# A change to a kernel

A Trainium2 kernel in Tile for eight cores. Each change is traced through the code before it is run; then its result is given, and at the end why.

## The inputs

From the reference program:

~~~python
D_MODEL = 1024
BATCH = 1
SEQ = 512
DEPTH = 1
N_HEADS_A = 8
HEAD_DIM = 64
WIDTH_A = N_HEADS_A * HEAD_DIM
KV_RANK = 128
IDX_HEADS = 8
IDX_DIM = 64
TOPK_MAX = 256
N_HEADS_B = 8
WIDTH_B = N_HEADS_B * HEAD_DIM
BLOCK_Q = 128
N_BUCKETS = 32
MAX_EXACT = N_BUCKETS // 2
MAX_DISTANCE = 128
ATTN_SCALE = HEAD_DIM ** -0.5
IDX_SCALE = (IDX_HEADS ** -0.5) * (IDX_DIM ** -0.5)
N_GROUPS = 4
EXPERTS_PER_GROUP = 8
N_EXPERTS = N_GROUPS * EXPERTS_PER_GROUP
D_EXPERT = 256
TOP_K_INNER = 2
PLE_DIM = 256
EPS = 1e-6
_COLS = [
    ("q_a", WIDTH_A),
    ("c_kv", KV_RANK),
    ("q_idx", IDX_HEADS * IDX_DIM),
    ("k_idx", IDX_DIM),
    ("w_idx", IDX_HEADS),
    ("qkv_b", 3 * WIDTH_B),
    ("gate_a", D_MODEL),
    ("gate_b", D_MODEL),
]
IN_COLS = sum(c for _, c in _COLS)
kernel_name = "hybrid_dsa_stickbreak_hmoe_block"
_drawn_inputs = setup_float32
def setup_float32(seed: int = 0) -> dict:
    key = jax.random.key(0)
    ks = jax.random.split(key, 24)
    f32 = jnp.float32
    def nrm(k, shape, fan_in):
        return jax.random.normal(k, shape, f32) * (fan_in ** -0.5)
    def gain(k, shape):
        return 1.0 + 0.05 * jax.random.normal(k, shape, f32)
    return {
        "x": jax.random.normal(ks[0], (BATCH, SEQ, D_MODEL), f32),
        "p": jax.random.normal(ks[1], (DEPTH, BATCH, SEQ, PLE_DIM), f32),
        "attn_norm": gain(ks[2], (DEPTH, D_MODEL)),
        "w_in": nrm(ks[3], (DEPTH, D_MODEL, IN_COLS), D_MODEL),
        "kv_norm": gain(ks[4], (DEPTH, KV_RANK)),
        "w_uk": nrm(ks[5], (DEPTH, N_HEADS_A, KV_RANK, HEAD_DIM), KV_RANK),
        "w_uv": nrm(ks[6], (DEPTH, N_HEADS_A, KV_RANK, HEAD_DIM), KV_RANK),
        "rel_bias": 0.5 * jax.random.normal(ks[7], (N_BUCKETS, N_HEADS_A), f32),
        "w_branch_a": nrm(ks[8], (DEPTH, WIDTH_A, D_MODEL), WIDTH_A),
        "w_branch_b": nrm(ks[9], (DEPTH, WIDTH_B, D_MODEL), WIDTH_B),
        "w_out": nrm(ks[10], (DEPTH, D_MODEL, D_MODEL), D_MODEL),
        "ffn_norm": gain(ks[11], (DEPTH, D_MODEL)),
        "w_r1": nrm(ks[12], (DEPTH, D_MODEL, N_GROUPS), D_MODEL),
        "b_r1": 0.01 * jax.random.normal(ks[13], (DEPTH, N_GROUPS), f32),
        "w_r2": nrm(ks[14], (DEPTH, N_GROUPS, D_MODEL, EXPERTS_PER_GROUP), D_MODEL),
        "b_r2": 0.01 * jax.random.normal(ks[15], (DEPTH, N_GROUPS, EXPERTS_PER_GROUP), f32),
        "w_gate": nrm(ks[16], (DEPTH, N_EXPERTS, D_MODEL, D_EXPERT), D_MODEL),
        "w_up": nrm(ks[17], (DEPTH, N_EXPERTS, D_MODEL, D_EXPERT), D_MODEL),
        "w_down": nrm(ks[18], (DEPTH, N_EXPERTS, D_EXPERT, D_MODEL), D_EXPERT),
        "ple_norm": gain(ks[19], (DEPTH, D_MODEL)),
        "w_ple_gate": nrm(ks[20], (DEPTH, D_MODEL, D_MODEL), D_MODEL),
        "w_ple": nrm(ks[21], (DEPTH, PLE_DIM, D_MODEL), PLE_DIM),
        "final_norm": gain(ks[22], (D_MODEL,)),
    }
def setup_float32(seed=0):
    import zlib
    import numpy as np
    out = dict(_drawn_inputs(seed))
    spreads = {}
    factors = {'kv_norm': 3.131, 'b_r1': 8.0, 'b_r2': 6.96, 'ple_norm': 18.36}
    for name, (base, spread) in spreads.items():
        noise = np.random.default_rng([zlib.crc32(name.encode()), seed]).standard_normal(out[name].shape)
        drawn = base * np.exp(spread * noise) if base else spread * noise
        out[name] = jnp.asarray(drawn.astype(out[name].dtype))
    for name, factor in factors.items():
        out[name] = (out[name] * factor).astype(out[name].dtype)
    return out
def setup_inputs():
    return {k: jnp.asarray(v).astype(jnp.bfloat16) for k, v in setup_float32(0).items()}
~~~

## The kernel

This version passes the check below.

~~~python
import math
import ml_dtypes
import numpy as np
import concourse.bass as bass
from concourse import mybir
from concourse.bass import AP
F32, BF, F16 = mybir.dt.float32, mybir.dt.bfloat16, mybir.dt.float16
ALU, ACTF, AX = mybir.AluOpType, mybir.ActivationFunctionType, mybir.AxisListType
CHIP = [list(range(8))]
EPS = 1e-6
BIG = 1e30
def D(name, ap):
    pass
class Exchanges:
    def __init__(self, tc, bufs, stream):
        self.names = list(bufs)
        self.ctx = tc.collective(replica_groups=CHIP, shared_outs=list(bufs.values()), sems=len(bufs), stream=stream)
        self.cc = self.ctx.__enter__()
    def _send(self, name, dst, src, **pattern):
        sem = self.cc.sems[self.names.index(name)]
        inc = self.cc.remote_dma_broadcast_einops(dst, src, remote_sem=sem, **pattern)
        self.cc.wait_inc(sem, inc, acquire=[dst])
    def gather(self, name, dst, src, pattern="R p f -> S p R f"):
        self._send(name, dst, src, repeat=pattern)
    def scatter(self, name, dst, src):
        self._send(name, dst, src, rearrange="R P S F -> S P R F")
    def close(self):
        self.ctx.__exit__(None, None, None)
def input_shard_spec():
    return {}
def _bucket(d):
    if d < 16:
        return max(d, 0)
    return min(31, 16 + int(math.log(d / 16) / math.log(8.0) * 16 + 1e-9))
SHARE = {}
for _group in (
    "wbb wpg", "wac wd", "wg wple", "hta ym", "h2a yall", "rel3 xT", "kta selT0", "rw x1", "widx yr",
    "hl x3", "az0 xm", "az1 sg3", "sp0 ple", "qt ybm", "qlo yam", "kb h2", "qb y", "s1 junk4", "hh x3g", "wuk h3", "cta th0",
    "ct th1", "cmask pT3", "sp1 hid0", "rel2 hid1", "vt pT2", "wqkv oe0", "sgo xp", "wba sel", "wout xg", "ukt selT1",
):
    for _name in _group.split():
        SHARE[_name] = _group.split()[0]
class Packer:
    def __init__(self):
        self.cols, self.at, self.n = [], {}, 0
    def add(self, name, a):
        full = np.zeros((128, a.shape[1]), np.float32)
        full[: a.shape[0]] = a
        self.at[name] = (self.n, a.shape[1])
        self.cols.append(full)
        self.n += a.shape[1]
    def array(self, dtype):
        return np.concatenate(self.cols, 1).astype(dtype)
def _tables():
    p = np.arange(128)
    ce, cb, cf = Packer(), Packer(), Packer()
    ce.add("ident", np.eye(128))
    cb.add("negtri", -(p[:, None] >= p[None, :]).astype(np.float32))
    cb.add("negone", -np.ones((128, 128)))
    for i in (1, 2, 3):
        for seg in (0, 1):
            if i == 1 and seg == 1:
                continue
            m = np.zeros((128, 128))
            for j in range(16):
                m[64 * seg + 16 * (i - 1) + j, 8 * j + np.arange(8)] = 1
            cb.add("rsel%d%d" % (i, seg), m)
    cb.add("iota64", np.tile(np.arange(64) + 1, (128, 1)))
    q = p % 64
    cb.add("tri64", (q[:, None] < q[None, :]).astype(np.float32))
    cb.add("one64", np.ones((128, 128)))
    cf.add("neghalf", -0.5 * np.ones((128, 8)))
    cf.add("ident32", np.eye(128))
    cf.add("jmask", (p[:, None] % 16 == np.arange(16)[None, :]).astype(np.float32))
    cf.add("bi", (q[:, None] // 16 == np.arange(4)[None, :]).astype(np.float32))
    cf.add("ones", np.ones((128, 128)))
    cf.add("pair", (q[:, None] == q[None, :]).astype(np.float32))
    key = np.arange(256)
    cm = np.full((8, 112, 256), -BIG, np.float32)
    neg0 = np.zeros((8, 128, 128), np.float32)
    for c in range(8):
        for i in (1, 2, 3):
            for seg in (0, 1):
                if i == 1 and seg == 1:
                    continue
                for j in range(16):
                    k = key + 256 * seg
                    cm[c, 64 * seg + 16 * (i - 1) + j] = np.where(k <= 128 * i + 16 * c + j, -1e-30 * k, -BIG)
        neg0[c] = np.where(np.arange(128)[None, :] <= 16 * c + p[:, None] // 8, 0.0, -BIG)
    oh = np.zeros((32, 384), np.float32)
    for v in range(384):
        d = 256 - v
        if d >= 0:
            oh[_bucket(d), v] += 1
            oh[31, v] -= 1
    return ce, cb, cf, cm, neg0, oh
def kernel(tc, ins, outs):
    nc = tc.nc
    out = outs[0]
    pool = tc.sbuf_pool(name="sb", bufs=1)
    psum = tc.psum_pool(name="ps", bufs=1)
    with pool as sb, psum as pp, tc.manual_schedule():
        _body(tc, nc, ins, out, sb, pp)
def _body(tc, nc, ins, out, sb, pp):
    V, S, G, T, SP = nc.vector, nc.scalar, nc.gpsimd, nc.tensor, nc.sync
    def st(name, shape, dt=BF):
        return sb.tile(shape, dt, name=name, tag=SHARE.get(name, name))
    def pt(bank, name, shape, dt=F32):
        return pp.tile(shape, dt, name=name, tag="bank%d" % bank)
    def mm(o, l, r, start=True, stop=True):
        T.matmul(o, lhsT=l, rhs=r, start=start, stop=stop)
    BFN = ml_dtypes.bfloat16
    ce_, cb_, cf_, cm_, neg0_, oh_ = _tables()
    cet = nc.inline_tensor(ce_.array(BFN), name="ce_table")
    cbt = nc.inline_tensor(cb_.array(BFN), name="cb_table")
    cft = nc.inline_tensor(cf_.array(np.float32), name="cf_table")
    cmt = nc.inline_tensor(cm_.reshape(896, 256), name="cm_table")
    ngt = nc.inline_tensor(neg0_.reshape(1024, 128).astype(BFN), name="neg0_table")
    oht = nc.inline_tensor(oh_.astype(BFN), name="oh_table")
    ce = st("ce", [128, ce_.n])
    cb = st("cb", [128, cb_.n])
    cf = st("cf", [128, cf_.n], F32)
    def B(name, p0=0, p1=128):
        pk, tile_ = (ce_, ce) if name in ce_.at else (cb_, cb)
        a, n = pk.at[name]
        return tile_[p0:p1, a : a + n]
    n1 = cf_.at["pair"][0]
    def C(name, p0=0, p1=128):
        a, n = cf_.at[name]
        return cf[p0:p1, a : a + n]
    zz = st("zz", [128, 512])
    V.memset(zz[:], 0.0)
    def warm(n, bank=7, cols=512):
        w = pt(bank, "warm", [128, 512])
        for _ in range(n):
            mm(w[:, 0:cols], zz[:, 0:128], zz[:, 0:cols])
    def zero(bank):
        mm(bank, zz[:, 0:128], zz[:, 0 : bank.shape[1]], True, False)
    def flat(ap):
        return ap.rearrange("p a b -> p (a b)")
    kta = st("kta", [128, 8, 64], F32)
    hta = st("hta", [128, 8, 8, 64])
    cta = st("cta", [128, 8, 64])
    obx = st("obx", [64, 8, 64])
    sgx = st("sgx", [128, 16, 64], F16)
    h2a = st("h2a", [128, 2, 8, 256])
    ca = st("ca", [128, 8, 4], F32)
    early = Exchanges(tc, {
        "kta": kta[:], "hta": hta[:], "cta": cta[:], "obx": obx[:], "sgx": sgx[:], "h2a0": h2a[:, 0], "ca": ca[:], "h2a1": h2a[:, 1],
    }, "early")
    S.preload_act_table_set("natural_log_exp_and_others")
    x = ins["x"][0]
    xo = x.rearrange("(i c j) d -> c i j d", i=4, c=8)
    win = ins["w_in"][0].rearrange("(k p) n -> p k n", p=128)
    SP.dma_start(out=ce[:], in_=cet[:])
    gn = st("gn", [8, 2, 128])
    S.dma_start(out=gn[:, 0], in_=ins["attn_norm"][0].rearrange("(k p) -> k p", p=128))
    SP.dma_start(out=cf[:, 0:n1], in_=cft[:, 0:n1])
    widx = st("widx", [128, 8, 584])
    SP.dma_start(out=widx[:, :, 512:584], in_=win[:, :, 1152:1224])
    pid = SP.partition_id()
    pidS = S.partition_id()
    x2 = st("x2", [64, 1024])
    for i in range(4):
        e, pe = (SP, pid) if i % 2 == 0 else (S, pidS)
        e.dma_start(out=x2[16 * i : 16 * i + 16], in_=xo[bass.ds(pe, 1), i].rearrange("o j d -> (o j) d"))
    cmask = st("cmask", [112, 256], F32)
    SP.dma_start(out=cmask[:], in_=cmt[bass.ds(pid * 112, 112)])
    for q in range(4):
        SP.dma_start(out=widx[:, 2 * q : 2 * q + 2, 0:512], in_=win[:, 2 * q : 2 * q + 2, 640:1152])
    SP.dma_start(out=cf[:, n1:], in_=cft[:, n1:])
    rb = st("rb", [32, 8])
    SP.dma_start(out=rb[:], in_=ins["rel_bias"][:])
    SP.dma_start(out=gn[:, 1], in_=ins["ffn_norm"][0].rearrange("(k p) -> k p", p=128))
    oh = st("oh", [32, 272])
    SP.dma_start(out=oh[:], in_=oht[:, bass.ds(pid * -16 + 112, 272)])
    wqkv = st("wqkv", [128, 8, 3, 64])
    def load_qkv(s):
        SP.dma_start(out=wqkv[:, :, s], in_=win[:, :, bass.ds(pid * 64 + (1224 + 512 * s), 64)])
    load_qkv(0)
    def tick(dst):
        V.tensor_copy(out=dst, in_=zz[0:1, 0:1])
    def after(dst, src):
        G.tensor_copy(out=dst, in_=src)
    def power(dst):
        a, _ = cf_.at["neghalf"]
        G.tensor_tensor(out=dst, in0=dst, in1=cf[0 : dst.shape[0], a : a + dst.shape[1]], op=ALU.pow)
    def rstd(dst, src, n):
        V.tensor_scalar(out=dst, in0=src, scalar1=1.0 / n, scalar2=EPS, op0=ALU.mult, op1=ALU.add)
        power(dst)
    rw = st("rw", [128, 3, 240], F32)
    G.memset(rw[:], 0.0)
    warm(10)
    gcol = st("gcol", [128, 2, 8], F32)
    pg = pt(0, "pg", [128, 8], BF)
    T.transpose(out=pg[:], in_=gn[:, 0], identity=B("ident", 0, 8)[:, 0:8])
    V.tensor_copy(out=gcol[:, 0], in_=pg[:])
    hg = st("hg", [128, 8, 64], F32)
    hl = st("hl", [128, 8, 2, 64])
    px = pt(1, "px", [128, 8, 64], BF)
    for k in range(8):
        T.transpose(out=px[:, k], in_=x2[:, 128 * k : 128 * k + 128], identity=B("ident", 0, 64)[:, 0:64])
    psc = pt(6, "psc", [112, 256])
    mm(psc[:], C("ident32", 0, 112)[:, 0:112], cmask[:], True, False)
    warm(1)
    ss2 = st("ss2", [64, 1], F32)
    junk = st("junk", [64, 1024])
    S.activation(out=junk[:], in_=x2[:], func=ACTF.Square, accum_out=ss2[:])
    for hf in range(2):
        ks = slice(4 * hf, 4 * hf + 4)
        V.tensor_tensor(out=hg[:, ks], in0=px[:, ks], in1=gcol[:, 0, ks].unsqueeze(2).to_broadcast([128, 4, 64]), op=ALU.mult)
    r2 = st("r2", [64, 1], F32)
    rstd(r2[:], ss2[:], 1024)
    for hf in range(2):
        ks = slice(4 * hf, 4 * hf + 4)
        S.copy(out=hl[:, ks, 0], in_=hg[:, ks])
        V.tensor_tensor(out=hl[:, ks, 1], in0=hg[:, ks], in1=hl[:, ks, 0], op=ALU.subtract)
    pk = pt(2, "pk", [128, 2, 64])
    pw8 = pt(3, "pw8", [128, 8])
    for k in range(8):
        for e in range(2):
            mm(pk[64 * e : 64 * e + 64], widx[:, k, 512:576], hl[:, k], k == 0, k == 7)
    rdg = st("rdg", [64, 64], F32)
    V.tensor_scalar(out=rdg[:], in0=C("ident32", 0, 64)[:, 0:64], scalar1=r2[:], scalar2=None, op0=ALU.mult)
    prb = pt(5, "prb", [128, 64])
    mm(prb[:], C("ones", 0, 64), rdg[:])
    rbc = st("rbc", [128, 64], F32)
    S.copy(out=rbc[:], in_=prb[:])
    ks2 = st("ks2", [128, 2, 64], F32)
    V.tensor_tensor(out=ks2[:], in0=pk[:], in1=rbc[:].unsqueeze(1).to_broadcast([128, 2, 64]), op=ALU.mult)
    kto = st("kto", [128, 64], F32)
    V.tensor_tensor(out=kto[:], in0=ks2[:, 0], in1=ks2[:, 1], op=ALU.add)
    early.gather("kta", kta[:], kto[:])
    hh = st("hh", [128, 8, 64])
    V.tensor_tensor(out=hh[:], in0=hg[:], in1=rbc[:].unsqueeze(1).to_broadcast([128, 8, 64]), op=ALU.mult)
    early.gather("hta", hta[:], hh[:], "R p k f -> S p R k f")
    bs = st("bs", [8, 272])
    bd = nc.dram_tensor("bias_rows", [128, 288], BF)
    tb = st("tb", [128, 256])
    pq = pt(4, "pq", [128, 4, 2, 64])
    zero(pq[:].rearrange("p m s t -> p (m s t)"))
    def project_q(k):
        for m in range(4):
            mm(pq[:, m], widx[:, k, 128 * m : 128 * m + 128], hl[:, k], False, k == 7 and m == 3)
    project_q(0)
    project_q(1)
    for k in range(2, 8):
        project_q(k)
    for k in range(8):
        mm(pw8[:], flat(hl[:, k]), widx[:, k, 576:584], k == 0, k == 7)
    qlo = st("qlo", [128, 4, 64], F32)
    S.copy(out=qlo[:], in_=pq[:, :, 1])
    G.tensor_copy(out=wqkv[0:1, 0, 1, 0:1], in_=hh[0:1, 0, 0:1])
    load_qkv(1)
    load_qkv(2)
    wac = st("wac", [128, 8, 640])
    for q in range(4):
        SP.dma_start(out=wac[:, 2 * q : 2 * q + 2], in_=win[:, 2 * q : 2 * q + 2, 0:640])
    wg = st("wg", [128, 8, 256])
    SP.dma_start(out=wg[:], in_=win[:, :, bass.ds(pid * 256 + 2760, 256)])
    gkv = st("gkv", [64, 128])
    SP.dma_start(out=gkv[:], in_=ins["kv_norm"][0:1].to_broadcast([64, 128]))
    SP.dma_start(out=cb[:], in_=cbt[:])
    qt = st("qt", [128, 4, 4, 16], F32)
    V.tensor_tensor(
        out=qt[:].rearrange("p i m j -> p m i j"),
        in0=pq[:, :, 0].rearrange("p m (i j) -> p m i j", i=4),
        in1=qlo[:].rearrange("p m (i j) -> p m i j", i=4),
        op=ALU.add,
    )
    ktv = kta[:].rearrange("p r (i j) -> p i r j", i=4)
    segs = [(1, 0, 256), (2, 0, 256), (2, 1, 128), (3, 0, 256), (3, 1, 256)]
    rels = {}
    def relu_scores(i):
        w = 128 * (i + 1)
        pr = pt(3 - i, "pr", [128, w])
        for e in range(2):
            h = slice(64 * e, 64 * e + 64)
            mm(pr[h], flat(qt[h, i]), ktv[h, 0 : i + 1])
        rels[i] = st("rel%d" % i, [128, w], F32)
        S.activation(out=rels[i][:], in_=pr[:], func=ACTF.Relu)
    relu_scores(3)
    w8 = st("w8", [128, 8], F32)
    V.tensor_copy(out=w8[:], in_=pw8[:])
    aw = st("aw", [128, 2, 4, 16], F32)
    for e in range(2):
        V.tensor_tensor(
            out=aw[:, e],
            in0=w8[:].rearrange("p (m e) -> p e m", e=2)[:, e].unsqueeze(2).to_broadcast([128, 4, 16]),
            in1=C("jmask").unsqueeze(1).to_broadcast([128, 4, 16]),
            op=ALU.mult,
        )
    relu_scores(2)
    pw = pt(3, "pw", [128, 4])
    mm(pw[:], aw[:].rearrange("p e m j -> p (e m j)"), C("bi"))
    whj = st("whj", [128, 4], F32)
    V.tensor_copy(out=whj[:], in_=pw[:])
    for i in (3, 2, 1):
        V.tensor_scalar(out=rw[:, i - 1, 112:128], in0=C("jmask"), scalar1=whj[:, i : i + 1], scalar2=None, op0=ALU.mult)
    relu_scores(1)
    for i in (3, 2, 1):
        for _, seg, sw in [s for s in segs if s[0] == i]:
            o = 112 - (64 * seg + 16 * (i - 1))
            mm(psc[:, 0:sw], rw[:, i - 1, o : o + 112], rels[i][:, 256 * seg : 256 * seg + sw], False, i == 1)
    s0 = st("s0", [112, 256], F32)
    pb = pt(5, "pb", [8, 272])
    mm(pb[:], rb[:], oh[:])
    S.copy(out=s0[:], in_=psc[:])
    S.copy(out=bs[:], in_=pb[:])
    SP.dma_start(out=AP(bd, 0, [[288, 8], [8 * 288 + 1, 16], [1, 272]]), in_=bs[:].unsqueeze(1).to_broadcast([8, 16, 272]))
    D("s0", s0[:])
    s1 = st("s1", [112, 256], F32)
    top = st("top", [112, 128], F32)
    def topk(a, b, hooks={}):
        for r in range(a, b):
            src = psc if r == 0 else s1
            V.max(out=top[:, 8 * r : 8 * r + 8], in_=src[:])
            if r < 15:
                V.match_replace(out=s1[:], in_to_replace=top[:, 8 * r : 8 * r + 8], in_values=src[:], imm_value=-3e38)
            for dst in hooks.get(r, ()):
                tick(dst)
    wuk = st("wuk", [128, 8, 64])
    wuv = st("wuv", [128, 8, 64])
    wbb = st("wbb", [64, 8, 1024])
    wba = st("wba", [128, 4, 1024])
    wout = st("wout", [128, 8, 1024])
    xr = st("xr", [128, 512])
    neg0 = st("neg0", [128, 128])
    r1n = st("r1n", [8, 128, 4])
    r2n = st("r2n", [32, 128, 8])
    brt = st("brt", [128, 36])
    brn = st("brn", [128, 32])
    gbc = st("gbc", [128, 3, 512])
    pown = st("pown", [64, 256])
    wbv = ins["w_branch_b"][0].rearrange("(h d) n -> d h n", d=64)
    wav = ins["w_branch_a"][0].rearrange("(m p) n -> p m n", p=128)
    wov = ins["w_out"][0].rearrange("(k p) n -> p k n", p=128)
    thr = st("thr", [128, 1], F32)
    V.memset(thr[:], 0.0)
    topk(0, 16, {
        2: [xr[0:1, 0:1], wuk[0:1, 0, 0:1]],
        3: [wuv[0:1, 0, 0:1], wbb[0:1, 0, 0:1]],
        5: [wbb[0:1, 4, 0:1]],
        8: [wba[0:1, 0, 0:1]],
        10: [wba[0:1, 2, 0:1]],
    })
    def small_loads():
        SP.dma_start(out=r1n[:], in_=ins["w_r1"][0].rearrange("(k p) g -> k p g", p=128))
        for g in range(4):
            SP.dma_start(out=r2n[8 * g : 8 * g + 8], in_=ins["w_r2"][0, g].rearrange("(k p) e -> k p e", p=128))
        SP.dma_start(out=neg0[:], in_=ngt[bass.ds(pid * 128, 128)])
        SP.dma_start(out=brt[:, 0:4], in_=ins["b_r1"][0:1].to_broadcast([128, 4]))
        SP.dma_start(out=brn[:], in_=ins["b_r2"].rearrange("o g e -> o (g e)").to_broadcast([128, 32]))
    for n in range(2):
        SP.dma_start(out=xr[64 * n : 64 * n + 64], in_=x2[:, 512 * n : 512 * n + 512])
    SP.dma_start(out=wuk[:], in_=ins["w_uk"][0].rearrange("h c d -> c h d"))
    SP.dma_start(out=wuv[:], in_=ins["w_uv"][0].rearrange("h c d -> c h d"))
    SP.dma_start(out=tb[:], in_=AP(bd, 16, [[288, 128], [1, 256]]))
    for q in range(2):
        if q:
            small_loads()
        SP.dma_start(out=wbb[:, 4 * q : 4 * q + 4], in_=wbv[:, 4 * q : 4 * q + 4])
    po_ = ins["p"][0, 0].rearrange("(i c j) d -> c i j d", i=4, c=8)
    for i in range(4):
        SP.dma_start(out=pown[16 * i : 16 * i + 16], in_=po_[bass.ds(pid, 1), i].rearrange("o j d -> (o j) d"))
    for q in range(2):
        SP.dma_start(out=wba[:, 2 * q : 2 * q + 2], in_=wav[:, 2 * q : 2 * q + 2])
    def load_out(q):
        tick(wout[0:1, 2 * q, 0:1])
        SP.dma_start(out=wout[:, 2 * q : 2 * q + 2], in_=wov[:, 2 * q : 2 * q + 2])
    wgu = st("wgu", [128, 4, 8, 512])
    def load_gu(g, s, half=None, on=None):
        src = ins[("w_gate", "w_up")[s]][0].rearrange("(g c) (k p) f -> c g p k f", c=8, p=128)
        for hf in (0, 1) if half is None else (half,):
            ks = slice(4 * hf, 4 * hf + 4)
            first = wgu[0:1, g, 4 * hf, 256 * s : 256 * s + 1]
            if on is None:
                tick(first)
            else:
                after(first, on)
            SP.dma_start(out=wgu[:, g, ks, 256 * s : 256 * s + 256], in_=src[bass.ds(pid, 1), g, :, ks].rearrange("o p k f -> (o p) k f"))
    hn = hta[:].rearrange("p r k (i j) -> p k i r j", i=4)
    pqk = pt(0, "pqk", [128, 512])
    for k in range(8):
        mm(pqk[:], flat(wqkv[:, k, 0:2]), hn[:, k], k == 0, k == 7)
    pv = pt(1, "pv", [64, 512])
    def project_v(a, b):
        for k in range(a, b):
            mm(pv[:], wqkv[:, k, 2], hn[:, k], k == 0, k == 7)
    qb = st("qb", [64, 512])
    kb = st("kb", [64, 512])
    S.mul(out=qb[:], in_=pqk[0:64], mul=0.125)
    S.copy(out=kb[:], in_=pqk[64:128])
    project_v(0, 5)
    pz, azt, spt, at = {}, {}, {}, {}
    for j in (3, 2, 1, 0):
        pz[j] = pt((6, 4, 3, 2)[j], "z%d" % j, [128, 512 - 128 * j])
        mm(pz[j][:], kb[:, 128 * j : 128 * j + 128], qb[:, 128 * j : 512], True, True)
        azt[j] = st("az%d" % j, [128, 512 - 128 * j], F32)
        spt[j] = st("sp%d" % j, [128, 2, 512 - 128 * j])
    pc = pt(7, "pc", [64, 128])
    for k in range(8):
        mm(pc[:], hh[:, k], wac[:, k, 512:640], k == 0, k == 7)
    project_v(5, 8)
    pgas = []
    def gate_columns(s):
        pgas.append(pt((0, 5)[s], "pga", [128, 8, 64]))
        for k in range(8):
            mm(pgas[s][:], wg[:, k, 128 * s : 128 * s + 128], hta[:, :, k], k == 0, k == 7)
    gate_columns(0)
    def sp_abs(j):
        S.activation(out=azt[j][:], in_=pz[j][:], func=ACTF.Abs)
    def sp_relu(j):
        S.activation(out=spt[j][:, 0], in_=pz[j][:], func=ACTF.Relu)
    def sp_exp(j):
        S.activation(out=azt[j][:], in_=azt[j][:], func=ACTF.Exp, scale=-1.0)
    def sp_ln(j):
        S.activation(out=spt[j][:, 1], in_=azt[j][:], func=ACTF.Ln, bias=1.0)
        G.affine_select(
            out=spt[j][:, :, 0:128], in_=spt[j][:, :, 0:128], pattern=[[0, 2], [1, 128]], compare_op=ALU.is_gt, fill=0.0, base=0,
            channel_multiplier=-1,
        )
    def cum(j, blocks=None):
        for j2 in blocks or range(3, j - 1, -1):
            o = 128 * (j2 - j)
            for s in range(2):
                T.matmul(
                    pz[j][:, o:], lhsT=B("negtri") if j2 == j else B("negone"), rhs=spt[j2][:, s], start=False,
                    stop=j2 == j and s == 1, skip_group_check=True,
                )
    def sp_out(j):
        at[j] = st("a%d" % j, [128, 512 - 128 * j])
        S.activation(out=at[j][:], in_=pz[j][:], func=ACTF.Exp)
        G.affine_select(
            out=at[j][:, 0:128], in_=at[j][:, 0:128], pattern=[[1, 128]], compare_op=ALU.is_gt, fill=0.0, base=0, channel_multiplier=-1
        )
    ssc = st("ssc", [64, 1], F32)
    junk3 = st("junk3", [64, 128])
    rc = st("rc", [64, 1], F32)
    cn0 = st("cn0", [64, 128], F32)
    cn = st("cn", [64, 128])
    cto = st("cto", [128, 64])
    pct = pt(7, "pct", [128, 64], BF)
    sp_abs(3)
    sp_abs(2)
    sp_exp(3)
    sp_relu(3)
    S.activation(out=junk3[:], in_=pc[:], func=ACTF.Square, accum_out=ssc[:])
    G.tensor_scalar(out=rc[:], in0=ssc[:], scalar1=1.0 / 128, scalar2=EPS, op0=ALU.mult, op1=ALU.add)
    power(rc[:])
    sp_ln(3)
    sp_exp(2)
    sp_relu(2)
    S.activation(out=cn0[:], in_=pc[:], func=ACTF.Copy, scale=rc[:])
    G.tensor_tensor(out=cn[:], in0=cn0[:], in1=gkv[:], op=ALU.mult)
    sp_ln(2)
    vt = st("vt", [64, 512])
    S.copy(out=vt[:], in_=pv[:])
    sp_abs(1)
    sp_exp(1)
    T.transpose(out=pct[:], in_=cn[:], identity=B("ident", 0, 64)[:, 0:64])
    S.copy(out=cto[:], in_=pct[:])
    early.gather("cta", cta[:], cto[:])
    pqa = pt(5, "pqa", [128, 4, 64])
    for m in range(4):
        for k in range(8):
            mm(pqa[:, m], wac[:, k, 128 * m : 128 * m + 128], hh[:, k], k == 0, k == 7)
    sp_relu(1)
    sp_ln(1)
    qat = st("qat", [128, 4, 64])
    S.copy(out=qat[:], in_=pqa[:])
    puk = pt(7, "puk", [128, 4, 128], BF)
    for m in range(4):
        T.transpose(out=puk[:, m], in_=flat(wuk[:, 2 * m : 2 * m + 2]), identity=B("ident"))
    pvt = pt(1, "pvt", [128, 4, 64], BF)
    for i in range(4):
        T.transpose(out=pvt[:, i], in_=vt[:, 128 * i : 128 * i + 128], identity=B("ident", 0, 64)[:, 0:64])
    sp_abs(0)
    sp_exp(0)
    sp_relu(0)
    sp_ln(0)
    for j in (3, 2, 1):
        cum(j)
    cum(0, (3, 2, 1))
    ct = st("ct", [128, 4, 8, 16])
    G.tensor_copy(out=ct[:], in_=cta[:].rearrange("p r (i j) -> p i r j", i=4))
    ukt = st("ukt", [128, 4, 128])
    S.copy(out=ukt[:], in_=puk[:])
    vb = st("vb", [128, 4, 64])
    S.copy(out=vb[:], in_=pvt[:])
    sp_out(3)
    sp_out(2)
    cum(0, (0,))
    pabs = []
    for e in range(2):
        pab = pt((2, 3)[e], "pab", [128, 4, 64])
        for m in range(4):
            mm(pab[:, m], ukt[64 * e : 64 * e + 64, m], qat[64 * e : 64 * e + 64, m])
        pabs.append(pab)
    pcn = pt(7, "pcn", [128, 4, 128], BF)
    for i in range(4):
        T.transpose(out=pcn[:, i], in_=flat(ct[:, i]), identity=B("ident"))
    sp_out(1)
    sp_out(0)
    qab = st("qab", [128, 4, 16, 8])
    for e in range(2):
        S.mul(
            out=qab[:].rearrange("p i j (m e) -> p e i m j", e=2)[:, e],
            in_=pabs[e][:].rearrange("p m (i j) -> p i m j", i=4),
            mul=0.125,
        )
    pls = {}
    def logits(i):
        w = 128 * (i + 1)
        pl = pt((2, 3, 6, 4)[i], "pl%d" % i, [128, w])
        mm(pl[:], flat(qab[:, i]), ct[:, 0 : i + 1].rearrange("p i r j -> p (i r j)"), True, False)
        if i == 0:
            mm(pl[:], B("ident"), tb[:, 128:256], False, False)
            mm(pl[:], B("ident"), neg0[:], False, True)
        else:
            mm(pl[:, w - 256 : w], B("ident"), tb[:], False, False)
        pls[i] = pl
    def masked(i):
        mine = [s for s in segs if s[0] == i]
        for n, (_, seg, sw) in enumerate(mine):
            mm(pls[i][:, 256 * seg : 256 * seg + sw], B("rsel%d%d" % (i, seg), 0, 112), negm[:, 0:sw], False, n == len(mine) - 1)
    prs, sms, nms = {}, {}, {}
    def rowmax(i):
        nms[i] = st("nm%d" % i, [128, 1], F32)
        V.tensor_reduce(out=nms[i][:], in_=pls[i][:], axis=AX.X, op=ALU.max, negate=True)
    def expo(i):
        w = 128 * (i + 1)
        prs[i] = st("p%d" % i, [128, w])
        sms[i] = st("sm%d" % i, [128, 1], F32)
        S.activation(out=prs[i][:], in_=pls[i][:], func=ACTF.Exp, bias=nms[i][:], accum_out=sms[i][:])
    ot = st("ot", [128, 8, 4, 16])
    ptrs, pTs, pots = {}, {}, {}
    def norm(i):
        V.reciprocal(out=sms[i][:], in_=sms[i][:])
        V.tensor_scalar(out=prs[i][:], in0=prs[i][:], scalar1=sms[i][:], scalar2=None, op0=ALU.mult)
    def trans(i):
        if i % 2:
            ptrs[i] = pt((0, 6, 0, 4)[i], "ptr", [128, 7, 128], BF)
        else:
            ptrs[i] = ptrs[i + 1]
        for b in range(i + 1):
            T.transpose(out=ptrs[i][:, b + (0 if i % 2 else i + 2)], in_=prs[i][:, 128 * b : 128 * b + 128], identity=B("ident"))
    def evict(i, copy):
        pTs[i] = st("pT%d" % i, [128, i + 1, 128])
        o = 0 if i % 2 else i + 2
        copy(out=pTs[i][:], in_=ptrs[i][:, o : o + i + 1])
    def values(i):
        if i % 2:
            pots[i // 2] = pt((2, 3)[i // 2], "pot", [128, 2, 16, 8])
        pot = pots[i // 2][:, i % 2]
        for b in range(i + 1):
            mm(flat(pot), cnat[:, b], pTs[i][:, b], b == 0, b == i)
    po = pt(1, "po", [64, 512])
    for j in range(4):
        mm(po[:, 128 * j :], vb[:, j], at[j][:], j == 0, j == 3)
    for i in (3, 2, 1, 0):
        logits(i)
    obs = st("obs", [64, 8, 4, 16])
    S.copy(out=obs[:], in_=po[:].rearrange("p (i c j) -> p c i j", i=4, c=8))
    D("obs", obs[:])
    early.scatter("obx", obx[:], obs[:].rearrange("p c i j -> p c (i j)"))
    cnat = st("cnat", [128, 4, 128])
    S.copy(out=cnat[:], in_=pcn[:])
    pto = pt(7, "pto", [128, 2, 64], BF)
    for k in range(2):
        T.transpose(out=pto[:, k], in_=pown[:, 128 * k : 128 * k + 128], identity=B("ident", 0, 64)[:, 0:64])
    pot_ = st("pot_", [128, 2, 64])
    S.copy(out=pot_[:], in_=pto[:])
    mg = st("mg", [48, 128], F32)
    ta = top[64:112]
    rev = AP(ta.tensor, ta.offset + 127, [list(ta.ap[0]), [-1, 128]])
    V.tensor_tensor(out=mg[:], in0=top[0:48], in1=rev, op=ALU.max)
    V.tensor_reduce(out=thr[0:48], in_=mg[:], axis=AX.X, op=ALU.min)
    V.tensor_copy(out=thr[64:112], in_=thr[0:48])
    negm = st("negm", [112, 256])
    V.tensor_scalar(out=negm[:], in0=s0[:], scalar1=thr[0:112], scalar2=-BIG, op0=ALU.is_lt, op1=ALU.mult)
    D("negm", negm[:])
    for i in (3, 2, 1):
        masked(i)
        load_out(3 - i)
        rowmax(i)
        expo(i)
    load_out(3)
    rowmax(0)
    expo(0)
    pwr = pt(7, "pwr", [128, 37, 8], BF)
    T.transpose(out=pwr[:, 36], in_=gn[:, 1], identity=B("ident", 0, 8)[:, 0:8])
    for g in range(4):
        T.transpose(out=pwr[:, g], in_=r1n[:, :, g], identity=B("ident", 0, 8)[:, 0:8])
    for e in range(8):
        T.transpose(out=pwr[:, 4 + 4 * e : 8 + 4 * e], in_=r2n[:, :, e], identity=B("ident", 0, 32)[:, 0:32])
    gate_columns(1)
    S.copy(out=gcol[:, 1], in_=pwr[:, 36])
    S.preload_act_table_set("exp_and_others")
    sgo = st("sgo", [128, 8, 2, 64], F16)
    for s in range(2):
        S.activation(out=sgo[:, :, s], in_=pgas[s][:], func=ACTF.Tanh, scale=0.5)
    early.scatter("sgx", sgx[:].rearrange("p (r s) t -> p r (s t)", s=2), sgo[:].rearrange("p r s t -> p r (s t)"))
    G.tensor_copy(out=brt[:, 4:36].rearrange("p (e g) -> p g e", g=4), in_=brn[:].rearrange("p (g e) -> p g e", g=4))
    for i in (3, 2, 1, 0):
        norm(i)
        trans(i)
    for i in (3, 2, 1, 0):
        evict(i, V.tensor_copy)
    for i in (3, 2, 1, 0):
        values(i)
    for c0 in (2, 0):
        V.tensor_copy(out=ot[:, :, c0 : c0 + 2], in_=pots[c0 // 2][:].rearrange("p i j h -> p h i j"))
    load_gu(0, 0)
    load_gu(0, 1)
    for s, nm_ in enumerate(("ffn_norm", "ple_norm", "final_norm")):
        for n in range(2):
            v = ins[nm_][0:1] if nm_ != "final_norm" else ins[nm_][:].unsqueeze(0)
            SP.dma_start(out=gbc[64 * n : 64 * n + 64, s], in_=v[:, 512 * n : 512 * n + 512].to_broadcast([64, 512]))
    pyb = pt(1, "pyb", [128, 8, 64])
    def heads_b(r0, r1_):
        for r in range(r0, r1_):
            for h in range(8):
                mm(pyb[:, r], wbb[:, h, 128 * r : 128 * r + 128], obx[:, h], h == 0, h == 7)
    heads_b(0, 4)
    wrg = st("wrg", [128, 8, 36], F32)
    V.tensor_tensor(
        out=wrg[:].rearrange("p k c -> p c k"), in0=pwr[:, 0:36], in1=gcol[:, 1].unsqueeze(1).to_broadcast([128, 36, 8]), op=ALU.mult
    )
    ybm = st("ybm", [128, 8, 64])
    def branch_b(hf):
        hs = slice(4 * hf, 4 * hf + 4)
        V.scalar_tensor_tensor(out=ybm[:, hs], in0=sgx[:, 8 + 4 * hf : 12 + 4 * hf], scalar=1.0, in1=pyb[:, hs], op0=ALU.add, op1=ALU.mult)
    def merge(src, r0, r1_, first, last):
        for r in range(r0, r1_):
            for n in range(2):
                mm(px1[64 * n : 64 * n + 64], src[:, r], wout[:, r, 512 * n : 512 * n + 512], first and r == 0, last and r == 7)
    pu = pt(4, "pu", [128, 4, 64])
    for h in range(8):
        e = h % 2
        mm(pu[64 * e : 64 * e + 64, h // 2], wuv[:, h], flat(ot[:, h]))
    oat = st("oat", [128, 4, 64])
    V.tensor_copy(out=oat[:], in_=pu[:])
    D("oat", oat[:])
    heads_b(4, 8)
    px1 = pt(7, "px1", [128, 512])
    branch_b(0)
    branch_b(1)
    yam = st("yam", [128, 8, 64])
    for hf in range(2):
        pya = pt((2, 3)[hf], "pya", [128, 4, 64])
        for r in range(4):
            for m in range(4):
                q = 4 * hf + r
                mm(pya[:, r], wba[:, m, 128 * q : 128 * q + 128], oat[:, m], m == 0, m == 3)
        hs = slice(4 * hf, 4 * hf + 4)
        V.scalar_tensor_tensor(out=yam[:, hs], in0=sgx[:, hs], scalar=1.0, in1=pya[:], op0=ALU.add, op1=ALU.mult)
        V.tensor_tensor(out=yam[:, hs], in0=yam[:, hs], in1=ybm[:, hs], op=ALU.add)
        if hf == 0:
            load_gu(1, 0)
    D("yam", yam[:])
    load_gu(1, 1)
    merge(yam, 0, 8, True, True)
    wd = st("wd", [128, 4, 2, 1024])
    wple = st("wple", [128, 2, 1024])
    wpg = st("wpg", [128, 8, 1024])
    wdv = ins["w_down"][0].rearrange("(g c) (k p) f -> c g p k f", c=8, p=128)
    wpv = ins["w_ple_gate"][0].rearrange("(k p) n -> p k n", p=128)
    x1 = st("x1", [128, 512], F32)
    junk4 = st("junk4", [128, 512])
    xT = st("xT", [128, 4, 2, 64], F32)
    r1_ss = st("r1_ss", [128, 2], F32)
    pss = pt(1, "pss", [128, 1])
    for q in range(2):
        cs = slice(256 * q, 256 * q + 256)
        V.scalar_tensor_tensor(out=x1[:, cs], in0=px1[:, cs], scalar=0.5, in1=xr[:, cs], op0=ALU.mult, op1=ALU.add)
    D("x1", x1[:])
    for q in range(2):
        cs = slice(256 * q, 256 * q + 256)
        ptx = pt((0, 4)[q], "ptx", [128, 2, 128])
        for m in range(2):
            T.transpose(out=ptx[:, m], in_=x1[:, 256 * q + 128 * m : 256 * q + 128 * m + 128], identity=C("ident32"))
        S.activation(out=junk4[:, cs], in_=x1[:, cs], func=ACTF.Square, accum_out=r1_ss[:, q : q + 1])
        V.tensor_copy(out=xT[:, 2 * q : 2 * q + 2].rearrange("p m n t -> p m (n t)"), in_=ptx[:])
    for q in range(2):
        mm(pss[:], C("pair"), r1_ss[:, q : q + 1], q == 0, q == 1)
    r1 = st("r1", [128, 1], F32)
    rstd(r1[:], pss[:], 1024)
    h2 = st("h2", [128, 512])
    def gather_h2(q):
        early.gather("h2a%d" % q, h2a[:, q], h2[:, 256 * q : 256 * q + 256])
    for q in range(2):
        cs = slice(256 * q, 256 * q + 256)
        V.scalar_tensor_tensor(out=h2[:, cs], in0=x1[:, cs], scalar=r1[:], in1=gbc[:, 0, cs], op0=ALU.mult, op1=ALU.mult)
        if q == 0:
            gather_h2(0)
    plg = pt(2, "plg", [128, 36])
    for k in (0, 4, 1, 5, 2, 6, 3, 7):
        for dup in range(2):
            mm(plg[64 * dup : 64 * dup + 64], xT[:, k % 4, k // 4], wrg[:, k], k == 0, k == 7)
    lg = st("lg", [128, 36], F32)
    V.scalar_tensor_tensor(out=lg[:], in0=plg[:], scalar=r1[:], in1=brt[:], op0=ALU.mult, op1=ALU.add)
    D("lg", lg[:])
    ngm = st("ngm", [128, 1], F32)
    V.tensor_reduce(out=ngm[:], in_=lg[:, 0:4], axis=AX.X, op=ALU.max, negate=True)
    gsel = st("gsel", [128, 4], F32)
    V.tensor_scalar(out=gsel[:], in0=lg[:, 0:4], scalar1=ngm[:], scalar2=0.0, op0=ALU.add, op1=ALU.is_lt)
    ge = st("ge", [128, 4], F32)
    gs = st("gs", [128, 1], F32)
    S.activation(out=ge[:], in_=lg[:, 0:4], func=ACTF.Exp, bias=ngm[:], accum_out=gs[:])
    em = st("em", [128, 4, 8], F32)
    V.scalar_tensor_tensor(
        out=em[:], in0=gsel[:].unsqueeze(2).to_broadcast([128, 4, 8]), scalar=-BIG, in1=lg[:, 4:36].rearrange("p (e g) -> p g e", g=4),
        op0=ALU.mult, op1=ALU.add,
    )
    emf = flat(em[:])
    t8 = st("t8", [128, 8], F32)
    V.max(out=t8[:], in_=emf)
    nb = st("nb", [128, 1], F32)
    V.tensor_scalar(out=nb[:], in0=t8[:, 0:1], scalar1=t8[:, 1:2], scalar2=-0.5, op0=ALU.add, op1=ALU.mult)
    ew = st("ew", [128, 32], F32)
    S.activation(out=ew[:], in_=emf, func=ACTF.Tanh, bias=nb[:])
    V.reciprocal(out=gs[:], in_=gs[:])
    tm = st("tm", [128, 32], F32)
    V.tensor_scalar(out=tm[:], in0=emf, scalar1=t8[:, 1:2], scalar2=gs[:], op0=ALU.is_ge, op1=ALU.mult)
    cm = st("cm", [128, 8, 4], F32)
    V.scalar_tensor_tensor(
        out=cm[:].rearrange("p c g -> p g c"), in0=ew[:].rearrange("p (g c) -> p g c", g=4), scalar=1.0,
        in1=tm[:].rearrange("p (g c) -> p g c", g=4), op0=ALU.add, op1=ALU.mult,
    )
    D("cm", cm[:])
    early.scatter("ca", ca[:], cm[:])
    gather_h2(1)
    early.close()
    load_gu(2, 0, None, cm[0:1, 0, 0:1])
    load_gu(2, 1, None, cm[0:1, 0, 0:1])
    for s in range(2):
        load_gu(3, s, None, cm[0:1, 0, 0:1])
    warm(12)
    msk = st("msk", [128, 8, 4])
    V.tensor_scalar(out=msk[:], in0=ca[:], scalar1=0.0, scalar2=None, op0=ALU.is_gt)
    for g in range(4):
        SP.dma_start(out=wd[:, g], in_=wdv[bass.ds(pid, 1), g].rearrange("o p k f -> (o p) k f"))
    SP.dma_start(out=wple[:], in_=ins["w_ple"][0].rearrange("(k p) n -> p k n", p=128))
    def load_pg(q):
        SP.dma_start(out=wpg[:, 2 * q : 2 * q + 2], in_=wpv[:, 2 * q : 2 * q + 2])
    load_pg(0)
    load_pg(2)
    ppos = pt(4, "ppos", [128, 8, 4])
    mm(ppos[:], B("tri64", 0, 64), msk[0:64], True, False)
    for r in range(7):
        mm(ppos[:, r + 1 :], B("one64", 0, 64), msk[0:64, r].unsqueeze(1).to_broadcast([64, 7 - r, 4]), False, r == 6)
    pgx = {}
    for kh in range(2):
        for n in range(2):
            pgx[n, kh] = pt((5, 6, 0, 1)[2 * kh + n], "pgx", [128, 2, 256])
            zero(flat(pgx[n, kh][:]))
    slot = st("slot", [128, 8, 4])
    V.scalar_tensor_tensor(out=slot[:], in0=ppos[:], scalar=1.0, in1=msk[:], op0=ALU.add, op1=ALU.mult)
    sel = st("sel", [128, 8, 4, 64])
    for r in range(0, 8, 2):
        V.tensor_tensor(
            out=sel[:, r : r + 2].rearrange("p r g s -> p (r g) s"),
            in0=B("iota64").unsqueeze(1).to_broadcast([128, 8, 64]),
            in1=slot[:, r : r + 2].rearrange("p r g -> p (r g)").unsqueeze(2).to_broadcast([128, 8, 64]),
            op=ALU.is_equal,
        )
    selv = sel[:].rearrange("p r g s -> p r (g s)")
    ctot = st("ctot", [128, 8])
    with nc.allow_low_precision("routing weights feed a bf16 matmul"):
        V.tensor_reduce(out=ctot[:], in_=ca[:], axis=AX.X, op=ALU.add)
    selTs, oes = [], []
    xg = st("xg", [128, 2, 4, 256])
    for kh in range(2):
        for r in range(8):
            for k in range(2):
                for n in range(2):
                    mm(
                        pgx[n, kh][:, k], h2a[64 * n : 64 * n + 64, kh, r, 128 * k : 128 * k + 128], selv[64 * n : 64 * n + 64, r],
                        False, r == 7 and k == 1,
                    )
        for n in range(2):
            (S.copy if n else V.tensor_copy)(out=xg[:, n, 2 * kh : 2 * kh + 2], in_=pgx[n, kh][:])
    yr2 = st("yr", [128, 2, 8, 256])
    yall = st("yall", [128, 2, 8, 256])
    late = Exchanges(tc, {"yr0": yr2[:, 0], "yr1": yr2[:, 1], "out0": yall[:, 0], "out1": yall[:, 1]}, "late")
    def weights_of(p):
        sv = selv[:, :, 128 * p : 128 * p + 128]
        pcw = pt((3, 7)[p], "pcw", [128, 1])
        for r in range(8):
            mm(pcw[:], sv[0:64, r], ctot[0:64, r : r + 1], r == 0, r == 7)
        cw = st("cw%d" % p, [128, 1], F32)
        V.tensor_scalar(out=cw[:], in0=pcw[:], scalar1=0.25, scalar2=None, op0=ALU.mult)
        pst = pt((4, 6)[p], "pst", [128, 8, 64], BF)
        for r in range(8):
            T.transpose(out=pst[:, r], in_=sv[0:64, r], identity=B("ident", 0, 64)[:, 0:64])
        selT = st("selT%d" % p, [128, 8, 64])
        S.activation(out=selT[:], in_=pst[:], func=ACTF.Copy, scale=cw[:])
        selTs.append(selT)
    def gate_up(p):
        pgu = pt((2, 5)[p], "pgu", [128, 2, 4, 64])
        zero(pgu[:].rearrange("p e f s -> p (e f s)"))
        for kh in range(2):
            for n in range(2):
                for k in (2 * kh, 2 * kh + 1):
                    for e in range(2):
                        for f in range(4):
                            mm(
                                pgu[:, e, f], wgu[:, 2 * p + e, 4 * n + k, 128 * f : 128 * f + 128],
                                xg[:, n, k, 128 * p + 64 * e : 128 * p + 64 * e + 64], False, (n, k, e, f) == (1, 3, 1, 3),
                            )
        th = st("th%d" % p, [128, 2, 2, 64], F32)
        S.activation(out=th[:], in_=pgu[:, :, 0:2], func=ACTF.Tanh, scale=0.5)
        V.scalar_tensor_tensor(out=th[:], in0=th[:], scalar=1.0, in1=pgu[:, :, 0:2], op0=ALU.add, op1=ALU.mult)
        hid = st("hid%d" % p, [128, 2, 2, 64])
        V.tensor_tensor(out=hid[:], in0=th[:], in1=pgu[:, :, 2:4], op=ALU.mult)
        return hid
    def down(p, hid):
        oe = st("oe%d" % p, [128, 1024])
        for n in range(2):
            pdn = pt((0, 1, 3, 4)[2 * p + n], "pdn", [128, 512])
            for f in range(2):
                for e in range(2):
                    mm(pdn[64 * e : 64 * e + 64], hid[:, e, f], wd[:, 2 * p + e, f, 512 * n : 512 * n + 512], f == 0, f == 1)
            (S.copy if n else V.tensor_copy)(out=oe[:, 512 * n : 512 * n + 512], in_=pdn[:])
        oes.append(oe)
    hid0 = gate_up(0)
    weights_of(0)
    hid1 = gate_up(1)
    weights_of(1)
    down(0, hid0)
    down(1, hid1)
    px2 = pt(5, "px2", [128, 512])
    xm = st("xm", [128, 512], F32)
    ym2 = st("ym", [128, 2, 8, 256])
    yrs = [yr2[:, q] for q in range(2)]
    for q in range(2):
        for rr in range(4):
            py = pt((2, 5, 6, 7, 0, 1, 3, 4)[4 * q + rr], "py", [128, 2, 256])
            for r in (2 * rr, 2 * rr + 1):
                for p in range(2):
                    for n in range(2):
                        c0 = 512 * n + 256 * q
                        mm(py[64 * n : 64 * n + 64, r % 2], selTs[p][:, r], oes[p][:, c0 : c0 + 256], p == 0, p == 1)
            (S.copy if rr % 2 else V.tensor_copy)(out=ym2[:, q, 2 * rr : 2 * rr + 2], in_=py[:])
        late.scatter("yr%d" % q, yrs[q], ym2[:, q])
    for q in (1, 3):
        after(wpg[0:1, 2 * q, 0:1], ym2[0:1, 1, 7, 0:1])
        load_pg(q)
    ppl = pt(2, "ppl", [128, 512])
    for k in range(2):
        for n in range(2):
            mm(ppl[64 * n : 64 * n + 64], pot_[:, k], wple[:, k, 512 * n : 512 * n + 512], k == 0, k == 1)
    ple = st("ple", [128, 512], F32)
    S.mul(out=ple[:], in_=ppl[:], mul=0.5)
    xp = st("xp", [128, 512], F32)
    x3g = st("x3g", [128, 512])
    ssq = st("ssq", [128, 2], F32)
    h3 = st("h3", [128, 4, 2, 64])
    pgt = pt(6, "pgt", [128, 512])
    warm(3, 3)
    pss3 = pt(1, "pss3", [128, 1])
    p3s = [pt((7, 0)[q], "p3", [128, 2, 128], BF) for q in range(2)]
    def gather_y(q):
        cs = slice(256 * q, 256 * q + 256)
        for r in range(8):
            mm(px2[:, cs], B("ident"), yrs[q][:, r], r == 0, r == 7)
        V.tensor_tensor(out=xm[:, cs], in0=px2[:, cs], in1=x1[:, cs], op=ALU.add)
        S.activation(out=junk4[:, cs], in_=xm[:, cs], func=ACTF.Square, accum_out=ssq[:, q : q + 1])
        V.tensor_tensor(out=x3g[:, cs], in0=xm[:, cs], in1=gbc[:, 1, cs], op=ALU.mult)
    def turn(q):
        for m in range(2):
            T.transpose(out=p3s[q][:, m], in_=x3g[:, 256 * q + 128 * m : 256 * q + 128 * m + 128], identity=B("ident"))
        V.tensor_copy(out=h3[:, 2 * q : 2 * q + 2].rearrange("p m n t -> p m (n t)"), in_=p3s[q][:])
    def gate_y(q):
        for m in (2 * q, 2 * q + 1):
            for h in range(2):
                for n in range(2):
                    mm(
                        pgt[64 * n : 64 * n + 64], h3[:, m, h], wpg[:, 4 * h + m, 512 * n : 512 * n + 512],
                        m == 0 and h == 0, m == 3 and h == 1,
                    )
    gather_y(0)
    G.tensor_tensor(out=xp[:, 0:256], in0=xm[:, 0:256], in1=ple[:, 0:256], op=ALU.add)
    turn(0)
    gather_y(1)
    gate_y(0)
    turn(1)
    mm(pss3[:], C("pair"), ssq[:, 0:1], True, False)
    mm(pss3[:], C("pair"), ssq[:, 1:2], False, True)
    r3 = st("r3", [128, 1], F32)
    V.tensor_scalar(out=r3[:], in0=pss3[:], scalar1=4.0 / 1024, scalar2=4 * EPS, op0=ALU.mult, op1=ALU.add)
    power(r3[:])
    gate_y(1)
    D("xm", xm[:])
    G.tensor_tensor(out=xp[:, 256:], in0=xm[:, 256:], in1=ple[:, 256:], op=ALU.add)
    sg3 = st("sg3", [128, 512], F32)
    x3 = st("x3", [128, 512], F32)
    ss4 = st("ss4", [128, 2], F32)
    for q in range(2):
        cs = slice(256 * q, 256 * q + 256)
        S.activation(out=sg3[:, cs], in_=pgt[:, cs], func=ACTF.Tanh, scale=r3[:])
    for q in range(2):
        cs = slice(256 * q, 256 * q + 256)
        V.tensor_tensor(out=x3[:, cs], in0=sg3[:, cs], in1=ple[:, cs], op=ALU.mult)
        V.tensor_tensor(out=x3[:, cs], in0=x3[:, cs], in1=xp[:, cs], op=ALU.add)
        S.activation(out=junk4[:, cs], in_=x3[:, cs], func=ACTF.Square, accum_out=ss4[:, q : q + 1])
    pss4 = pt(3, "pss4", [128, 1])
    for q in range(2):
        mm(pss4[:], C("pair"), ss4[:, q : q + 1], q == 0, q == 1)
    r4 = st("r4", [128, 1], F32)
    V.tensor_scalar(out=r4[:], in0=pss4[:], scalar1=1.0 / 1024, scalar2=EPS, op0=ALU.mult, op1=ALU.add)
    power(r4[:])
    V.tensor_tensor(out=x3[:], in0=x3[:], in1=gbc[:, 2], op=ALU.mult)
    y = st("y", [128, 2, 256])
    for q in range(2):
        if q:
            V.tensor_scalar(out=y[:, q], in0=x3[:, 256:], scalar1=r4[:], scalar2=None, op0=ALU.mult)
        else:
            S.activation(out=y[:, q], in_=x3[:, 0:256], func=ACTF.Copy, scale=r4[:])
    for q in range(2):
        late.gather("out%d" % q, yall[:, q], y[:, q])
    late.close()
    ov = out[0].rearrange("(i r j) (n q f) -> q n i j r f", i=4, r=8, n=2, q=2)
    for q in range(2):
        for n in range(2):
            for i in range(4):
                p0 = 64 * n + 16 * i
                (SP if n else S).dma_start(out=ov[q, n, i], in_=yall[p0 : p0 + 16, q])
~~~

## The check

Each version is built for the chip and then run in the instruction-level simulator with its race detector on. The run must end, and the outputs must be finite and agree with the reference within bounds. A version can fail by a data race, a semaphore race, a deadlock, NaN or inf, wrong values, a read of memory that it has not written, or a refusal by the build. The simulator fills memory that was never written with NaN and refuses most reads of bytes that still belong to an earlier tile. Tile gives a tile its slot at its first write; tiles of one tag take their slots in the order in which the code first writes them, while other ready work may be reordered; a deadlock over slots is found when the kernel is built.

## Change 1, to the kernel above

~~~diff
--- before.py
+++ after.py
@@ -4,6 +4,7 @@
 import concourse.bass as bass
 from concourse import mybir
 from concourse.bass import AP
+from concourse.libnrt import PhysicalAddress, get_dma_mask_from_physical, logical_to_physical_core_id
 F32, BF, F16 = mybir.dt.float32, mybir.dt.bfloat16, mybir.dt.float16
 ALU, ACTF, AX = mybir.AluOpType, mybir.ActivationFunctionType, mybir.AxisListType
 CHIP = [list(range(8))]
@@ -13,7 +14,7 @@
     pass
 class Exchanges:
     def __init__(self, tc, bufs, stream):
-        self.names = list(bufs)
+        self.tc, self.names = tc, list(bufs)
         self.ctx = tc.collective(replica_groups=CHIP, shared_outs=list(bufs.values()), sems=len(bufs), stream=stream)
         self.cc = self.ctx.__enter__()
     def _send(self, name, dst, src, **pattern):
@@ -24,6 +25,18 @@
         self._send(name, dst, src, repeat=pattern)
     def scatter(self, name, dst, src):
         self._send(name, dst, src, rearrange="R P S F -> S P R F")
+    def to_first(self, name, slots, src):
+        sem = self.cc.sems[self.names.index(name)]
+        for arm in self.tc.SwitchCoreId([mybir.EngineType.Pool]):
+            rank, node = arm.logical % 8, arm.node_id_4
+            chip = [logical_to_physical_core_id(arm.logical - rank + r, node, trn_type="TRN2") for r in range(8)]
+            masks = [get_dma_mask_from_physical(core, chip[0]) for core in chip]
+            pa = PhysicalAddress.from_phys(chip[0], node_id=node)
+            self.cc.remote_dma(
+                slots[:, rank], src, remote_sem=sem, pid=pa.pnc, routing_id=pa.rid, dma_engine_mask=masks[rank]
+            )
+            if rank == 0:
+                self.cc.wait_inc(sem, sum(bin(m).count("1") for m in masks), acquire=[slots])
     def close(self):
         self.ctx.__exit__(None, None, None)
 def input_shard_spec():
@@ -782,8 +795,9 @@
         for n in range(2):
             (S.copy if n else V.tensor_copy)(out=xg[:, n, 2 * kh : 2 * kh + 2], in_=pgx[n, kh][:])
     yr2 = st("yr", [128, 2, 8, 256])
-    yall = st("yall", [128, 2, 8, 256])
-    late = Exchanges(tc, {"yr0": yr2[:, 0], "yr1": yr2[:, 1], "out0": yall[:, 0], "out1": yall[:, 1]}, "late")
+    yall = st("yall", [128, 8, 512])
+    G.memset(yall[:], 0.0)
+    late = Exchanges(tc, {"yr0": yr2[:, 0], "yr1": yr2[:, 1]}, "late")
     def weights_of(p):
         sv = selv[:, :, 128 * p : 128 * p + 128]
         pcw = pt((3, 7)[p], "pcw", [128, 1])
@@ -844,6 +858,8 @@
                         mm(py[64 * n : 64 * n + 64, r % 2], selTs[p][:, r], oes[p][:, c0 : c0 + 256], p == 0, p == 1)
             (S.copy if rr % 2 else V.tensor_copy)(out=ym2[:, q, 2 * rr : 2 * rr + 2], in_=py[:])
         late.scatter("yr%d" % q, yrs[q], ym2[:, q])
+    late.close()
+    final = Exchanges(tc, {"out": yall[:]}, "final")
     for q in (1, 3):
         after(wpg[0:1, 2 * q, 0:1], ym2[0:1, 1, 7, 0:1])
         load_pg(q)
@@ -912,18 +928,13 @@
     V.tensor_scalar(out=r4[:], in0=pss4[:], scalar1=1.0 / 1024, scalar2=EPS, op0=ALU.mult, op1=ALU.add)
     power(r4[:])
     V.tensor_tensor(out=x3[:], in0=x3[:], in1=gbc[:, 2], op=ALU.mult)
-    y = st("y", [128, 2, 256])
-    for q in range(2):
-        if q:
-            V.tensor_scalar(out=y[:, q], in0=x3[:, 256:], scalar1=r4[:], scalar2=None, op0=ALU.mult)
-        else:
-            S.activation(out=y[:, q], in_=x3[:, 0:256], func=ACTF.Copy, scale=r4[:])
-    for q in range(2):
-        late.gather("out%d" % q, yall[:, q], y[:, q])
-    late.close()
-    ov = out[0].rearrange("(i r j) (n q f) -> q n i j r f", i=4, r=8, n=2, q=2)
-    for q in range(2):
-        for n in range(2):
-            for i in range(4):
-                p0 = 64 * n + 16 * i
-                (SP if n else S).dma_start(out=ov[q, n, i], in_=yall[p0 : p0 + 16, q])
+    y = st("y", [128, 512])
+    S.activation(out=y[:, 0:256], in_=x3[:, 0:256], func=ACTF.Copy, scale=r4[:])
+    V.tensor_scalar(out=y[:, 256:], in0=x3[:, 256:], scalar1=r4[:], scalar2=None, op0=ALU.mult)
+    final.to_first("out", yall[:], y[:])
+    final.close()
+    ov = out[0].rearrange("(i r j) (n f) -> n i j r f", i=4, r=8, n=2)
+    for n in range(2):
+        for i in range(4):
+            p0 = 64 * n + 16 * i
+            (SP if n else S).dma_start(out=ov[n, i], in_=yall[p0 : p0 + 16])
~~~

### Trace

1. Diff inventory, in order.
 - Import: three physical-address helpers.
 - `Exchanges.__init__`: also stores `tc`.
 - `to_first`: new method. One `SwitchCoreId` on Pool, one `remote_dma` per arm into `slots[:, rank]`, and a `wait_inc` only where `rank == 0`.
 - `yall`: becomes `[128, 8, 512]` in tag `h2a`, is zeroed on Pool, and leaves `late`, which now has 2 semaphores instead of 4.
 - `late.close()` moves up to just after the two `yr` scatters. `final` opens there with one semaphore and the shared buffer `yall`.
 - Tail: `y` becomes `[128, 512]`, the two gathers become one `to_first`, and 16 output DMAs become 8.

2. Space. Old `yall` was 2*8*256*2 = 8192 bytes per partition; new is 8*512*2 = 8192. `h2a` is 2*8*256*2 = 8192, so the slot of tag `h2a` keeps its size. `y` stays at 1024 bytes under its own tag. No PSUM tile changes. Nothing grows.

3. Does the memset hit live `h2a` bytes? `yall`'s first write is `G.memset(yall[:], 0.0)`, so the slot is taken there. The last `h2a` readers are the `pgx` matmuls `h2a[64 * n : 64 * n + 64, kh, r, ...]`, with kh = 0 and 1 and r = 0..7, all written earlier in the code. The remote writes into `h2a` were acquired before those matmuls. The memset therefore waits for the release of `h2a`. GpSimd may write SBUF and no PSUM is involved, so the operand is legal.

4. Can that wait on Pool form a cycle? The memset waits for PE. PE waits for `sel`, hence `msk`, `ca` and the `h2a` exchanges. Those sends and waits precede the memset on Pool, as do the `after` copies of `load_gu`. Each core's `early` sends come before its own memset, so no peer can be starved either. The `yr` scatters, later on Pool, need the experts' results, which do not need `yall`. No cycle.

5. `late` with two names. `self.names.index("yr0")` is 0 and `"yr1"` is 1, with `sems=len(bufs)` = 2. Each semaphore takes one scatter and one `wait_inc`. `late.close()` follows both. The readers of `yr2` in `gather_y` come after the acquire `acquire=[dst]`, in the same shape as `ca` and `h2a` being read after `early.close()`. Nothing after the close sends through `late`.

6. Could a peer's final write land in core 0's `yall` before core 0's memset, and then be zeroed? `final` names `yall[:]` in `shared_outs` after the memset in trace order. Tile's collectives have ready signals that peers wait for. A shared buffer's ready must already follow earlier accesses of its bytes: `yr` lives in tag `widx`, which had an earlier tenant, and it is opened to peers in the same way. The memset is one more earlier access to the shared buffer. Closed to the extent that the ready signal covers every arm, which the code does not print.

7. `to_first` by hand. Arm rank 0: `masks[0]` for core 0 to itself, destination `yall[:, 0]`, then a wait. Arm rank 3: destination `yall[:, 3]` on `chip[0]`, mask `masks[3]`, no wait. Arm rank 7: `yall[:, 7]`. Slots are `[128, 512]` bf16 each, source `y[:]` is `[128, 512]` bf16. Shapes match and the eight destinations are disjoint.

8. Semaphore count. Rank r posts on `masks[r]`'s engines; the wait on core 0 is for the sum of set bits over the eight masks. The Trainium skill's DMA page says that each participating engine's last descriptor posts a strongly ordered +1, and that only the full count means landed. The wait is the full sum over all eight senders, so no partial arrival can meet it. One semaphore carries eight DMAs in flight, the case that page warns of, but there is no intermediate wait on it. Whether `remote_dma` adds exactly one per set bit, with no filler, lies in the builder. On cores 1 to 7 that semaphore receives nothing and nothing waits on it.

9. Order of `y`. ScalarE writes columns 0:256 from `x3[:, 0:256]`; VectorE writes 256:512. The send reads all 512 columns, so Pool waits on both engines. `r4` is a `[128, 1]` scalar in SBUF on both. Nothing rewrites `y`. The full tile is written before the read.

10. Output mapping. Previously `(n q f)` with f = 256 put column 512n + 256q + f at partition half n, buffer half q. Now `y` column 256q + f is one run of 512, and `(n f)` with f = 512 gives column 512n + f. Row (i, r, j) comes from `yall[64n + 16i + j, r]`; the destination `ov[n, i]` is `j r f` = 16 x 8 x 512, and the source `yall[p0 : p0 + 16]` is 16 x 8 x 512. For n = 1, i = 3: p0 = 112, partitions 112..127. Rank r owns rows (i, r, j) by `xo`. Correct on core 0.

11. Do the output DMAs on SP and ACT race with arrivals? On core 0 `acquire=[slots]` covers all of `yall`, and the output DMAs read it later in the trace. On cores 1..7 no remote write targets `yall`, so they read the memset's zeros: written, finite memory.

12. The removed gathers leave cores 1..7 with zeros in `out`. Is that a wrong value? It is if each core's copy is compared. The printed check speaks of "the outputs" without naming a core. The method name, the rank-only wait and the memset that exists only to keep the other copies defined all fit a result taken from the first core. The lines that would settle it are left out.

13. Weighing. Slot reuse, shapes, mapping and the `y` ordering close. Remaining doubts are the comparison of cores 1..7 (wrong values), then the builder's handling of readiness and increments in switch arms. The riskiest new access is the peers' write into `yall[:, rank]` on core 0; it is closed by the memset standing before `final = Exchanges(...)` and by the full-sum `wait_inc` with `acquire=[slots]`. A pass is forecast, with moderate confidence.

Verdict before the run: it passes the check (chance of passing: 62 in 100).

### Result

The version passed the check.

## Why change 1 passed

A near version read memory that it had not written, or went out of bounds:

~~~text
concourse.bass_interp.WorkerFailure: Worker process crashed during simulation: 2 (exit code 1), 3 (exit code 1), 4 (exit code 1), 5 (exit code 1), 6 (exit code 1), 7 (exit code 1), 8 (exit code 1)
Worker 2 raised RuntimeError: Attempt to read data for sbuf tensor yall_1406 (id: 158) accessed memory that's potentially conflicting with
- h2a_112 (line 120, id: 15)
(The other workers' errors are in this exception's `raised`, and on stderr.)
~~~

From that version to this one:

~~~diff
--- before.py
+++ after.py
@@ -796,4 +796,6 @@
             (S.copy if n else V.tensor_copy)(out=xg[:, n, 2 * kh : 2 * kh + 2], in_=pgx[n, kh][:])
     yr2 = st("yr", [128, 2, 8, 256])
+    yall = st("yall", [128, 8, 512])
+    G.memset(yall[:], 0.0)
     late = Exchanges(tc, {"yr0": yr2[:, 0], "yr1": yr2[:, 1]}, "late")
     def weights_of(p):
@@ -858,5 +860,4 @@
         late.scatter("yr%d" % q, yrs[q], ym2[:, q])
     late.close()
-    yall = st("yall", [128, 8, 512])
     final = Exchanges(tc, {"out": yall[:]}, "final")
     for q in (1, 3):
~~~

The risk is the read of `yall` by the output DMAs on seven cores. `to_first` sends every rank's slice to `chip[0]`, so on cores 1 to 7 nothing arrives in `yall`, yet every core runs the DMAs that read `yall[p0 : p0 + 16]`. Those bytes share a tag with the earlier tile: `SHARE` has the group "h2a yall".

In this version `G.memset(yall[:], 0.0)` writes the whole tile on each core before `final` opens, so every core reads bytes of its own tile. The memset takes the slot only after the `pgx` matmuls have read `h2a`.

The near version lacks that memset and opens `final` on an unwritten `yall`. Its message prints worker 2's error, a read for `yall_1406` that potentially conflicts with `h2a_112`, and names workers 2 to 8 as crashed, not worker 1. Seven of eight fits the rank-0-only arrivals; that worker 1 is core 0 is likely, not printed.

The deciding rule is the simulator's refusal to read bytes that still belong to an earlier tile, stated in the check and shown by the message. The old kernel was covered because `late.gather` wrote `yall` on all cores. The two versions also differ in where `yall` is declared; a version with only the memset changed was not run.

The trace in hindsight. The forecast was right. Step 11 decided it: on cores 1 to 7 the DMAs read "the memset's zeros", and step 3 placed that write after the last `h2a` reads.

Step 2 is false in that `y` stays "under its own tag": `SHARE` has the group "qb y", so `y` takes the slot of `qb`, which is also 1024 bytes per partition. The sizes still fit.

Step 4 is false where it puts the exchanges' "waits" before the memset on Pool: `wait_inc` here only declares the count and holds no engine, and the later readers of `ca` and `h2a` wait for it. The absence of a cycle stands.

Step 8 is false in "On cores 1 to 7 that semaphore receives nothing and nothing waits on it": the join pads the other arms up to the largest announced total, so the output DMAs after it wait for that count on those cores too.

Step 13 ranked the peers' write into core 0 as riskiest, while the one error printed from the near run, worker 2's, is a local read of `yall`.

Steps 6, 8 and 12 rested on left-out lines: the ready signal, increments per mask bit, and which core is compared. The pass settles these for the simulator only.

To carry over. When an exchange that filled a buffer on every core is narrowed to one receiver, check on each other core who writes that buffer, under its present tile, before any read that still runs on all cores.
